# A change to a kernel

A Trainium2 kernel in raw Bass. Each change is traced through the code before it is run; then its result is given, and at the end why.

## The inputs

From the reference program:

~~~python
D_MODEL = 1024
BATCH = 1
SEQ = 128
DEPTH = 1
DEC_BATCH = 1
DEC_SEQ = 512
PAST_LEN = 128
GRID_W = 64
RMS_EPS = 1e-6
S5_WIDTH = D_MODEL // 2
S5_GROUP = 16
S5_GROUPS = S5_WIDTH // S5_GROUP
S5_STATE = 64
HG_HEADS = 4
HG_DK = 128
HG_DV = (D_MODEL // 2) // HG_HEADS
HG_WIDTH = HG_HEADS * HG_DV
HG_KW = HG_HEADS * HG_DK
HG_CHUNK = 64
N_EXPERTS = 16
N_GROUPS = 4
EXPERTS_PER_GROUP = N_EXPERTS // N_GROUPS
TOP_K = 2
D_FF = D_MODEL
MOE_BLOCK = 128
IN_COLS = S5_WIDTH + 3 * HG_KW + 2 * HG_WIDTH + 2 * D_MODEL
IN_SPLITS = (S5_WIDTH, S5_WIDTH + HG_KW, S5_WIDTH + 2 * HG_KW, S5_WIDTH + 3 * HG_KW,
             S5_WIDTH + 3 * HG_KW + HG_WIDTH, S5_WIDTH + 3 * HG_KW + 2 * HG_WIDTH,
             S5_WIDTH + 3 * HG_KW + 2 * HG_WIDTH + D_MODEL)
kernel_name = 'hybrid_s5_hgrn2_moe_diffusion_step'
~~~

The reference program's inputs, by name, type and shape:

~~~text
x_prompt: float32 [1, 128, 1024]
x_sample: float32 [1, 512, 1024]
state_s5_re: float32 [1, 1, 2, 32, 64]
state_s5_im: float32 [1, 1, 2, 32, 64]
state_hg: float32 [1, 1, 2, 4, 128, 128]
c: float32 [1, 1024]
c_ctx: float32 [1024]
w_ada: float32 [1, 1024, 6144]
b_ada: float32 [1, 6144]
norm1_w: float32 [1, 1024]
norm2_w: float32 [1, 1024]
w_in: float32 [1, 1024, 5120]
s5_lam_re: float32 [1, 2, 32, 64]
s5_lam_im: float32 [1, 2, 32, 64]
s5_log_step: float32 [1, 2, 32]
s5_b_re: float32 [1, 32, 64, 16]
s5_b_im: float32 [1, 32, 64, 16]
s5_c_re: float32 [1, 32, 16, 64]
s5_c_im: float32 [1, 32, 16, 64]
s5_d: float32 [1, 32, 16]
s5_w_glu: float32 [1, 512, 512]
s5_b_glu: float32 [1, 512]
hg_lb_logits: float32 [1, 2, 512]
hg_norm_w: float32 [1, 512]
w_br_s5: float32 [1, 512, 1024]
w_br_hg: float32 [1, 512, 1024]
w_out: float32 [1, 1024, 1024]
router_w: float32 [1024, 16]
router_b: float32 [16]
moe_w_gate: float32 [1, 16, 1024, 1024]
moe_w_up: float32 [1, 16, 1024, 1024]
moe_w_down: float32 [1, 16, 1024, 1024]
norm_f_w: float32 [1024]
~~~

## The kernel

This version passes the check below. Parts that the changes do not touch are left out, as marked.

~~~python
import numpy as np
import concourse.bass as bass
from concourse import mybir
from contextlib import ExitStack
F32 = mybir.dt.float32
I32 = mybir.dt.int32
U8 = mybir.dt.uint8
ALU = mybir.AluOpType
ACT = mybir.ActivationFunctionType
AX = mybir.AxisListType
P = 128
D = 1024
KD = D // P
SAMPLE = 512
# ... lines 15 to 17 left out
CH = TOK // P
SCH = SAMPLE // P
EPS = 1e-6
BLK = 8
NB = TOK // BLK
SB = SAMPLE // BLK
PB = PROMPT // BLK
GROUPS, STATE, GC = 32, 64, 16
# ... lines 26 to 30 left out
HEADS = 4
LEVELS = 7
TINY = 2.0 ** -60
EXPERTS, EGROUPS, EPG = 16, 4, 4
MB = 64
OVER = (2 * TOK - EXPERTS) // MB
NBLK = EXPERTS + OVER
X_ROWS = (NBLK + 2) * MB
Y_ROWS = NBLK * MB
DFF = 1024
KF = DFF // P
# ... lines 42 to 48 left out
K_STEP = 10
SMALL = {}
_at = 0
# ... lines 52 to 58 stand in the diff
CONST = {"ident": (0, 128), "ones": (128, 128), "before": (256, 128), "reset_f": (384, 640), "reset_b": (1024, 640),
         "lower": (1664, 16), "eps": (1680, 1), "select": (1682, 2)}
CONST_COLS = 1696
def hybrid_step(nc, x_t, x_rows, pos_rows, small, const, masks, stream, w_out, norm_f, hg_state, router_w,
                w_gate, w_up, w_down, y_rows, s5_new, hg_new):
    ctx = ExitStack()
    with ctx:
        def sem(name):
            return ctx.enter_context(nc.semaphore(name))
        base = nc.sbuf_base
        base = (base + 63) // 64 * 64
        def at(name, offset, shape, dt=F32):
            return nc.alloc_sbuf_tensor_at(name, shape, dt, offset=base + offset)
# ... lines 72 to 101 left out
        ring0 = top[0]
# ... lines 103 to 150 left out
        diag = at("row_diag", qs0 + 33280, [P, 2, 512])
        a2_row = at("scale2_row", pool0, [P, 2, D])
        b2_row = at("shift2_row", pool0 + 8192, [P, 2, D])
        wo = at("w_out_sb", pool0 + 30720, [P, KD, D])
        xp = at("x_and_pos", pool0 + 63488, [P, 2, 2, D])
        x2 = at("x2", small_end, [P, CH, D])
# ... lines 157 to 168 stand in the diff
        ada_rows2 = [at(f"ada_rows2_{i}", pool0 + 51200 + 2048 * i, [P, GRP * P]) for i in range(3)]
        ada_rows2 += [ada_rows, ada_rows2[0]]
        rt = at("router_tiles", gone, [P, 24, CH * EXPERTS])
        rcmp = at("router_compare", gone + 24 * 320, [P, 2, CH * EXPERTS * EPG])
        rint = at("router_ints", gone + 24 * 320 + 2560, [P, 80], I32)
        rms2 = at("row_rms", gone + 24 * 320 + 2560 + 320, [P, 8 * CH])
        rw = at("router_w_sb", gone + 24 * 320 + 2560 + 512, [P, KD, EXPERTS])
        assert gone + 24 * 320 + 2560 + 512 + 512 <= small_end
        w_slot = [at(f"expert_w{s}", end - (s + 1) * 4096, [P, KD, P]) for s in range(3 * KF)]
        x_blk = at("x_block", qs0, [P, D])
        x_blk_t = at("x_block_t", qs0 + 4096, [P, KD, MB])
        act_t = at("act_t", qs0 + 8192, [P, KF, MB])
        y_blk = at("y_block", qs0 + 12288, [P, 512])
# ... lines 182 to 185 left out
        ps = ctx.enter_context(nc.psum_tensor("ps", [P, 8, 512], F32))
# ... lines 187 to 192 left out
        def bank(job):
            return ps[:, 6 + job % 2, :]
        u_dram = nc.dram_tensor("u_scratch", [4, P, BLK, NB], F32, kind="Internal").ap()
        g_dram = nc.dram_tensor("g_scratch", [GROUPS, GC, BLK, NB], F32, kind="Internal").ap()
        x_sorted = nc.dram_tensor("x_sorted", [X_ROWS, D], F32, kind="Internal").ap()
# ... lines 198 to 211 left out
        x_scattered = sem("x_scattered")
        gu_in = [sem(f"gu_in{s}") for s in range(KF)]
        dn_in = [sem(f"dn_in{s}") for s in range(KF)]
        route_ready = sem("route_ready")
# ... lines 216 to 222 left out
        act_took = sem("act_took")
        u_stored = sem("u_stored")
        u_loaded = sem("u_loaded")
        zeroed = sem("zeroed")
# ... lines 227 to 237 left out
        x_blk_in = sem("x_blk_in")
        y_copied = sem("y_copied")
        y_free = sem("y_free")
        xt_done = sem("xt_done")
        y_stored = sem("y_stored")
# ... lines 243 to 248 stand in the diff
        step_ready = sem("step_ready")
        lb_sub = sem("lb_sub")
        lb_exp = sem("lb_exp")
# ... lines 252 to 262 left out
        for_dve = sem("for_dve")
        node_ready = sem("node_ready")
        dve_took = sem("dve_took")
# ... lines 266 to 269 left out
        xt_copied = sem("xt_copied")
# ... lines 271 to 293 left out
        for name, count in (("ada1a", 3), ("ss1", 1), ("ada1b", 1), ("u", 4), ("v", 5), ("gt", 8), ("x", 8), ("ff", 4), ("fb_a", 2),
                            ("y", 4), ("fb_b", 2), ("q_a", 2), ("glu", 4), ("q_b", 2), ("ada2", 5), ("kt", 10), ("fill", 8), ("head", 9), ("gate", 12), ("h2t", 10)):
            A[name] = n
            n += count
# ... lines 298 to 304 stand in the diff
            a, m = SMALL[name]
            return sm[:, a:a + m]
        def con(name):
            a, m = CONST[name]
            return cst[:, a:a + m]
        def bc(ap, axis, m):
            shape = list(ap.shape)
            return ap.unsqueeze(axis).broadcast_to(tuple(shape[:axis] + [m] + shape[axis:]))
        ident, ones = con("ident"), con("ones")
        TOTAL, DEST = NBLK, NBLK + 1
        START = DEST + 2 * CH
        EXPERT = START + EXPERTS
        IN_MERGE = 12
        H2_JOBS = "T0 T1 L0 T2 L1 T3 L2 T4 L3 L4".split()
        def h2_job(kind, c):
            return A["h2t"] + H2_JOBS.index(kind + str(c))
# ... lines 321 to 326 left out
            return A["head"] + HEAD_JOBS.index(f"G{n}") if n < 4 else A["gate"] + n - 4
        def squares_job(c):
            return A["head"] + HEAD_JOBS.index(f"S{c}")
# ... lines 330 to 336 stand in the diff
            return A["fill"] + 2 * i
        def g_job(i):
            return A["fill"] + 2 * i + 1
        def node_job(s, c):
            return V["node"] + s * CH + c + min(4, (s + 1) // 3)
# ... lines 342 to 347 left out
        def _(sp):
            sp.dma_start(sm[:, :], small).then_inc(small_in, 16)
            sp.dma_start(x_tt[:, :, :], x_t).then_inc(x_in, 16)
            for s in range(RING):
                sp.dma_start(ring[:, s, :, :], stream[s, :, :, :]).then_inc(tile_in[s], 16)
                if s == 1:
                    sp.dma_start(cst[:, :], const).then_inc(const_in, 16)
            sp.dma_start(mask_f[:, :, :], masks).then_inc(masks_in, 16)
            with sp.Fori(1, TILES // RING) as i:
                for s in range(RING):
                    sp.wait_ge(tile_used, i * RING + (s - RING + 1))
                    sp.dma_start(ring[:, s, :, :], stream[bass.ds(i * RING + s, 1), :, :, :]
                                 .rearrange("a p k c -> p (a k) c")).then_inc(tile_in[s], 16)
            for t in range(TILES // RING * RING, TILES):
                sp.wait_ge(tile_used, t - RING + 1)
                sp.dma_start(ring[:, t % RING, :, :], stream[t, :, :, :]).then_inc(tile_in[t % RING], 16)
            sp.wait_ge(y_hg_ready, CH)
            sp.dma_start(wo[:, :, :], w_out).then_inc(wo_in, 16)
            sp.wait_ge(hg_out, 32)
            for c in range(2):
                sp.dma_start(xp[:, c, 0, :], x_rows[c, :, :]).then_inc(xp_in[c], 16)
                sp.dma_start(xp[:, c, 1, :], pos_rows[c, :, :]).then_inc(xp_in[c], 16)
            sp.wait_ge(tile_used, TILES)
            sp.dma_start(nf_row[:, :], norm_f[0:1, :].partition_broadcast(P)).then_inc(norm_f_in, 16)
            for c in range(2, CH):
                sp.wait_ge(x2_ready, c - 1)
                sp.dma_start(xp[:, c % 2, 0, :], x_rows[c, :, :]).then_inc(xp_in[c % 2], 16)
                if c < SCH:
                    sp.dma_start(xp[:, c % 2, 1, :], pos_rows[c, :, :]).then_inc(xp_in[c % 2], 16)
            sp.wait_ge(h2_ready, CH)
# ... lines 378 to 387 stand in the diff
                b = sp.value_load(rint[0:1, bass.ds(n + START, 1)], min_val=0, max_val=NBLK)
                e = sp.value_load(rint[0:1, bass.ds(n + EXPERT, 1)], min_val=0, max_val=EXPERTS - 1)
                for f in range(KF):
                    sp.wait_ge(gu_done, b * KF + (f + 1))
                    sp.dma_start(w_slot[3 * f][:, :, :], w_gate[bass.ds(e, 1), f, :, :, :]
                                 .rearrange("a p k c -> p (a k) c")).then_inc(gu_in[f], 16)
                    sp.dma_start(w_slot[3 * f + 1][:, :, :], w_up[bass.ds(e, 1), f, :, :, :]
                                 .rearrange("a p k c -> p (a k) c")).then_inc(gu_in[f], 16)
                for f in range(KF):
                    sp.wait_ge(down_done, b * KF + (f + 1))
                    sp.dma_start(w_slot[3 * f + 2][:, :, :], w_down[bass.ds(e, 1), f, :, :, :]
                                 .rearrange("a p k c -> p (a k) c")).then_inc(dn_in[f], 16)
            for c in range(CH):
                sp.wait_ge(fin_ready, c + 1)
                sp.dma_start(y_rows[c, :, :], fin[c][:, :]).then_inc(out_done, 16)
            sp.wait_ge(out_done, 16 * CH)
            sp.wait_ge(s5_out, 16)
# ... lines 405 to 412 left out
        ZEROED = 16 * ((X_ROWS + P - 1) // P + (OVER * MB + P - 1) // P - 2)
        @block.gpsimd
        def _(pool):
            steps = [0]
            def done(ins):
                steps[0] += 1
                ins.then_inc(pool_step, 1)
                pool.wait_ge(pool_step, steps[0])
# ... lines 421 to 423 left out
            pool.wait_ge(act_took, A["u"] + 4)
# ... lines 425 to 431 left out
            for r in range(0, X_ROWS, P):
                n = min(P, X_ROWS - r)
                pool.dma_start(x_sorted[r:r + n, :].rearrange("r (h d) -> r h d", h=2), bc(zero[0:n, :], 1, 2))\
                    .then_inc(zeroed, 16)
            for r in range(EXPERTS * MB, Y_ROWS, P):
                n = min(P, Y_ROWS - r)
                pool.dma_start(y_sorted[r:r + n, :].rearrange("r (h d) -> r h d", h=2), bc(zero[0:n, :], 1, 2))\
                    .then_inc(zeroed if r < Y_ROWS - 2 * P else y_stored, 16)
            pool.wait_ge(zeroed, ZEROED)
# ... lines 441 to 445 left out
            pool.wait_ge(act_took, A["y"] + 4)
# ... lines 447 to 461 left out
            pool.wait_ge(zeroed, ZEROED)
            pool.wait_ge(dest_ready, 1)
            pool.wait_ge(h2_ready, CH)
            for c in range(CH):
                for j in range(2):
                    pool.indirect_dma_start(out=x_sorted, out_offset=bass.IndirectOffsetOnAxis(ap=dest(c, j), axis=0),
                                            in_=h2[:, c, :], in_offset=None).then_inc(x_scattered, 16)
            pool.wait_ge(route_ready, 1)
            pool.sem_inc(y_copied, 1)
            blocks = pool.value_load(rint[0:1, TOTAL:TOTAL + 1], min_val=EXPERTS, max_val=NBLK)
            with pool.Fori(0, NBLK) as i:
                with pool.If(i < blocks):
# ... lines 474 to 476 left out
                    for half in range(2):
                        pool.dma_start(y_sorted[bass.ds(i * MB, MB), 512 * half:512 * half + 512],
                                       y_blk[MB * half:MB * half + MB, :]).then_inc(y_stored, 16)
                pool.nop()
            pool.wait_ge(y_stored, blocks * 32 + 32)
# ... lines 482 to 489 left out
        def _(act):
# ... lines 491 to 495 left out
            nc.scalar.activation(lt[:, 2, :], par("log_step"), ACT.Exp).then_inc(step_ready, 1)
            act.wait_ge(lb_sub, 1)
            nc.scalar.activation(lb[:, :], lb[:, :], ACT.Exp).then_inc(lb_exp, 1)
            def take(job, out, func, src=None, **kw):
                act.wait_ge(for_act, job + 1)
                nc.scalar.activation(out, pair(job) if src is None else src, func, **kw).then_inc(act_took, 1)
# ... lines 502 to 523 left out
            for m in range(4):
# ... lines 525 to 528 left out
                last.then_inc(act_took, 1)
# ... lines 530 to 532 left out
            for n in range(8):
                d, ri, half = n // 4, n // 2 % 2, n % 2
# ... lines 535 to 537 left out
            for n in range(8):
                d, ri, half = n // 4, n // 2 % 2, n % 2
                job = A["x"] + n
                c0 = d * 32 + ri * PAIRS + 8 * half
                src = pair(job).rearrange("p a (i b) -> p a i b", b=NB)
# ... lines 543 to 546 left out
                nc.scalar.activation(xh[:, SB + 1:NB + 1, c0:c0 + 8].rearrange("p s (a i) -> p a i s", a=2), two,
                                     ACT.Copy).then_inc(act_took, 1)
# ... lines 549 to 593 left out
            for n in range(10):
                d, c = divmod(n, CH)
                if n == CH:
                    act.wait_ge(for_dve, V["kv"] + 4)
                job = A["kt"] + n
                take(job, kd_t[:, c, :, :].rearrange("p h d -> p (h d)"), ACT.Copy, pair_flat(job)[:, 0, :])
            for n in range(len(STEPS)):
                exp_in_place(3 + n)
                if n % 3 == 1 and n < 12:
                    i = n // 3
                    act.wait_ge(for_dve, (V["ada2"] if i == 0 else end_job(i - 1)) + 1)
# ... lines 605 to 610 left out
            act.wait_ge(act_took, g_job(3) + 1)
            nc.scalar.activation(g_hg[:, :, :], g_hg[:, :, :], ACT.Silu).then_inc(g_ready, 1)
            def square_o(c):
                act.wait_ge(for_dve, V["o"] + c + 1)
                nc.scalar.activation(o_sq[:, c % 2, :, :], bank(V["o"] + c).rearrange("p (h t) -> p h t", h=HEADS),
                                     ACT.Square).then_inc(osq_ready, 1)
            def rstd_o(*chunks):
                for c in chunks:
                    if c >= 2:
                        act.wait_ge(dve_took, V["o"] + c - 1)
# ... lines 621 to 623 left out
                for c in chunks:
                    act.wait_ge(act_took, squares_job(c) + 1)
# ... lines 626 to 642 left out
            for n in range(4, 2 * KD):
                act.wait_ge(dve_took, br_job(n - 4, 1) + 1)
# ... lines 645 to 652 left out
            def take_h2(c):
                job = h2_job("T", c)
                act.wait_ge(for_act, job + 1)
                nc.scalar.activation(h2_t[c][:, :, :].rearrange("p (a k) t -> p a k t", a=2),
                                     pair_flat(job).rearrange("p a (k t) -> p a k t", t=P), ACT.Copy)\
                    .then_inc(act_took, 1)
# ... lines 659 to 672 left out
            take_logit(2)
            take_h2(4)
            take_logit(3)
# ... lines 676 to 692 stand in the diff
                        act.wait_ge(gu_done, i * KF + f + 1)
                        nc.scalar.activation(silu[:, f % 2, :], ps[:, f % 2, 0:MB], ACT.Silu).then_inc(silu_ready, 1)
                    act.wait_ge(xt_done, i + 2)
# ... lines 696 to 702 stand in the diff
                    .then_inc(fss_sum, 1)
                act.wait_ge(fss_sum, c + 1)
                nc.scalar.activation(rms2[:, 24 + c:25 + c], rms2[:, 16 + c:17 + c], ACT.Sqrt, scale=1.0 / D, bias=eps)\
                    .then_inc(fss_ready, 1)
        @block.vector
        def _(dve):
# ... lines 709 to 715 left out
            def done(ins):
                note(ins)
                settle()
            def took(ins, job):
                ins.then_inc(dve_took, 1)
                dve.wait_ge(dve_took, job + 1)
            def pos_add():
                xs = x_tt[:, :, 0:SAMPLE].rearrange("p k (r c) -> p k r c", c=64)
                row = bc(par("pos_row").rearrange("p (k r) -> p k r", r=8), 3, 64)
# ... lines 725 to 729 left out
            def norm2(c):
# ... lines 731 to 735 left out
                vec.tensor_tensor(h2[:, c, :], h2[:, c, :], b2_row[:, cv, :], ALU.add).then_inc(h2_ready, 1)
# ... lines 737 to 745 left out
            vec.tensor_tensor(lb[:, :], par("lb_logits"), par("lb_logits"), ALU.subtract).then_inc(lb_sub, 1)
# ... lines 747 to 815 left out
            def vectors(job, j0, count):
                dve.wait_ge(for_dve, job + 1)
                bias = bc(par("b_ada")[:, j0:j0 + count], 2, 2)
                src = bank(job)[:, 0:2 * count].rearrange("p (j v) -> p j v", v=2)
                took(vec.tensor_tensor(mod[:, j0:j0 + count, :], src, bias, ALU.add), job)
            dve.wait_ge(act_took, A["ss1"] + 1)
# ... lines 822 to 851 left out
            def take_kernels():
                for n in range(4):
                    job = V["k"] + n
                    dve.wait_ge(for_dve, job + 1)
                    src = bank(job).rearrange("p (j d c) -> p j d c", j=2, d=2)
# ... lines 857 to 883 left out
            dve.wait_ge(act_took, A["x"] + 8)
# ... lines 885 to 923 left out
            dve.wait_ge(act_took, A["ff"] + 4)
# ... lines 925 to 928 left out
            dve.wait_ge(act_took, fb_job(3) + 1)
# ... lines 930 to 933 left out
            for m in range(4):
                dve.wait_ge(act_took, A["glu"] + m + 1)
                out = y_s5[:, m, :].rearrange("p (b t) -> p t b", t=BLK)
                src = g_t[:, m, :].rearrange("p (t b) -> p t b", t=BLK)
                gate = sig_glu[:, :, :].rearrange("p a n -> p (a n)").rearrange("p (t b) -> p t b", t=BLK)
                vec.tensor_tensor(out, src, gate, ALU.mult).then_inc(glu_used, 1)
# ... lines 940 to 952 left out
            dve.wait_ge(act_took, q_job(3) + 1)
# ... lines 954 to 957 left out
            for n in range(8):
# ... lines 959 to 961 left out
                dve.wait_ge(for_dve, job + 1)
                src = bank(job).rearrange("p (h v) -> p h v", h=HEADS)
                if c == SCH:
                    last = vec.tensor_copy(st[:, d, SCH, :, :], src)
                else:
                    to = c + 1 if d == 0 else c - 1
# ... lines 968 to 974 left out
            def take_diag():
                for c in range(CH):
                    job = V["diag"] + c
                    dve.wait_ge(for_dve, job + 1)
                    took(vec.tensor_tensor(att[:, c, :, :], bank(job).rearrange("p (h t) -> p h t", h=HEADS),
                                           bc(ident, 1, HEADS), ALU.mult), job)
            def take_nodes(s):
                d, l = STEPS[s]
                dve.wait_ge(mask_ready, 1)
                half = (P // 2) >> l
# ... lines 985 to 987 left out
                for c in range(CH):
                    job = node_job(s, c)
                    dve.wait_ge(for_dve, job + 1)
                    of = mask[:, d * LEVELS + l, :].rearrange("p (n w c) -> p n w c", w=2, c=half)[:, :, side, :]
                    vec.copy_predicated(queries(att[:, c, :, :].rearrange("p h t -> p (h t)")), bc(of, 1, HEADS),
                                        queries(bank(job))).then_inc(dve_took, 1)
# ... lines 994 to 997 left out
            for s, (d, l) in enumerate(STEPS):
                half = (P // 2) >> l
# ... lines 1000 to 1026 left out
            dve.wait_ge(dve_took, V["o"])
# ... lines 1028 to 1037 left out
            for c in range(CH):
                job = V["o"] + c
                dve.wait_ge(rstd_ready, c + 1)
                dve.wait_ge(for_dve, job + 1)
                took(vec.tensor_tensor(o_sb[:, :, :], bank(job).rearrange("p (h t) -> p h t", h=HEADS),
                                       orms[:, c % 2, :, :], ALU.mult), job)
                for h in range(HEADS):
                    last = vec.scalar_tensor_tensor(y_hg[:, h, c * P:(c + 1) * P], o_sb[:, h, :],
                                                    par("hg_norm")[:, h:h + 1], g_hg[:, h, c * P:(c + 1) * P],
                                                    ALU.mult, ALU.mult)
                last.then_inc(y_hg_ready, 1)
                dve.wait_ge(y_hg_ready, c + 1)
            ROWS = ((g1_row, mod[:, 16:24, :]), (a2_row, scale2[:, :, :]), (b2_row, mod[:, 24:32, :]),
# ... lines 1051 to 1058 stand in the diff
                dve.wait_ge(for_dve, job + 1)
                took(vec.tensor_copy(ROWS[n // 4][0][:, n // 2 % 2, 512 * (n % 2):512 * (n % 2) + 512], bank(job)), job)
            make_diag(0)
            for m in range(KD):
                for w in range(2):
                    dve.wait_ge(act_took, gate_job(2 * m + w) + 1)
                    for a in range(2):
                        job = br_job(2 * m + w, a)
                        dve.wait_ge(for_dve, job + 1)
                        out = mtmp[:, a, :] if w == 0 else merged[:, m, a * HALF:(a + 1) * HALF]
                        took(vec.tensor_tensor(out, bank(job)[:, 0:HALF], gates[:, m % 2, w, a, :], ALU.mult), job)
                    n = 2 * m + w
                    if n < IN_MERGE:
# ... lines 1072 to 1077 stand in the diff
            for c in range(CH):
                cv = 0 if c < SCH else 1
                dve.wait_ge(xp_in[c % 2], 32 * (c // 2) + (32 if c < SCH else 16))
# ... lines 1081 to 1091 stand in the diff
            N_SC, N_SEL, N_RANK, N_GS, N_GR, N_M, N_W, N_D5, N_POS, N_CAR, N_CNT, N_OV, N_INC, N_OB, N_START, \
                N_AFTER, N_ROW, N_T1, N_T2, N_A, N_B = range(21)
            cmp1 = rcmp[:, 0, :].rearrange("p (g j k) -> p g j k", j=EPG, k=EPG)
# ... lines 1095 to 1124 left out
            dve.wait_ge(for_dve, job + 1)
            pre = bank(job)
            note(vec.tensor_copy(rt[:, N_T2, :], pre[:, 80:160]))
            took(vec.tensor_copy(rt[:, N_POS, :], pre[:, 0:80]), job)
            settle()
            for c in range(1, CH):
                if c == 1:
                    done(vec.tensor_copy(tile3(N_CAR)[:, 1, :], tile3(N_T2)[:, 0, :]))
                else:
                    done(vec.tensor_tensor(tile3(N_CAR)[:, c, :], tile3(N_CAR)[:, c - 1, :], tile3(N_T2)[:, c - 1, :],
# ... lines 1135 to 1140 stand in the diff
            done(vec.tensor_scalar(ov, cnt, 1.0 / MB, None, ALU.mult))
            done(vec.tensor_tensor(over, bc(ov, 2, more), bc(par("count")[:, 1:1 + more], 1, EXPERTS), ALU.is_gt))
            done(vec.tensor_reduce(ov, over, AX.X, ALU.add))
            place, key, turn = (rt[:, N_GR, 20 + 16 * j:36 + 16 * j] for j in range(3))
            ids = par("count")[:, 0:EXPERTS]
            sq1, sq2 = (rcmp[:, j, 0:EXPERTS * EXPERTS].rearrange("p (e o) -> p e o", e=EXPERTS) for j in range(2))
            done(vec.scalar_tensor_tensor(key, cnt, float(EXPERTS), ids, ALU.mult, ALU.add))
            done(vec.memset(key[:, 0:1], -1.0))
            done(vec.tensor_tensor(sq1, bc(key, 2, EXPERTS), bc(key, 1, EXPERTS), ALU.is_gt))
# ... lines 1150 to 1170 left out
            vec.tensor_copy(rint[:, DEST:DEST + 2 * CH], rt[:, N_D5, 0:10]).then_inc(dest_ready, 1)
            own = bc(par("count")[:, 0:NBLK], 2, EXPERTS)
            r1 = rcmp[:, :, :].rearrange("p a n -> p (a n)")[:, 0:NBLK * EXPERTS].rearrange("p (j e) -> p j e", j=NBLK)
            done(vec.tensor_tensor(r1, own, bc(after, 1, NBLK), ALU.is_ge))
            done(vec.tensor_reduce(rt[:, N_T1, 0:NBLK], r1, AX.X, ALU.add))
            note(vec.tensor_copy(rint[:, 0:NBLK], rt[:, N_T1, 0:NBLK]))
            done(vec.tensor_tensor(sq2, bc(ids, 2, EXPERTS), bc(place, 1, EXPERTS), ALU.is_equal))
            done(vec.tensor_tensor(sq1, sq2, bc(start, 1, EXPERTS), ALU.mult))
            note(vec.tensor_reduce(turn, sq1, AX.X, ALU.add))
            done(vec.tensor_tensor(sq2, sq2, bc(ids, 1, EXPERTS), ALU.mult))
            done(vec.tensor_reduce(key, sq2, AX.X, ALU.add))
            done(vec.tensor_reduce(ob[:, 0:1], after, AX.X, ALU.max))
            note(vec.tensor_copy(rint[:, TOTAL:TOTAL + 1], ob[:, 0:1]))
# ... lines 1184 to 1194 stand in the diff
            with dve.Fori(0, NBLK) as i:
                with dve.If(i < blocks):
                    for f in range(KF):
                        dve.wait_ge(silu_ready, i * KF + f + 1)
                        vec.tensor_tensor(act_t[:, f, :], silu[:, f % 2, :], ps[:, 2 + f % 2, 0:MB], ALU.mult)\
# ... lines 1200 to 1202 left out
                    vec.tensor_copy(y_blk[:, :], ps[:, 4, :]).then_inc(y_copied, 1)
# ... lines 1204 to 1215 left out
        def _(pe):
            mm = nc.tensor.matmul
            def act_bank(job):
                if job >= 3:
                    pe.wait_ge(act_took, job - 2)
            def dve_bank(job):
                if job >= 2:
                    pe.wait_ge(dve_took, job - 1)
# ... lines 1224 to 1257 left out
            def ada(job, t0, count):
                act_bank(job)
                for j in range(count):
                    w = tile(t0 + j)
                    for k in range(KD):
                        rows = slice(32 * (k % 4), 32 * (k % 4) + 32)
# ... lines 1264 to 1269 left out
            def select(job, raw, rows, j0, count):
                pe.wait_ge(act_took, raw + 1)
# ... lines 1272 to 1281 left out
            def outputs(c):
# ... lines 1283 to 1291 left out
                last.then_inc(for_dve, 1)
# ... lines 1293 to 1313 left out
            last.then_inc(for_dve, 1)
# ... lines 1315 to 1330 left out
            for n in range(8):
                d, ri, half = n // 4, n // 2 % 2, n % 2
# ... lines 1333 to 1340 left out
            pe.wait_ge(act_took, A["gt"] + 8)
            for n in range(8):
                d, ri, half = n // 4, n // 2 % 2, n % 2
# ... lines 1344 to 1353 left out
            for n in range(4):
# ... lines 1355 to 1357 left out
                for jj in range(2):
                    j = 4 * (n // 2) + 2 * jj + g2
                    rows = slice(g2 * STATE, (g2 + 1) * STATE)
# ... lines 1361 to 1370 left out
                last.then_inc(for_dve, 1)
# ... lines 1372 to 1377 left out
            for n in range(4):
# ... lines 1379 to 1386 left out
                for i in range(4):
                    pr = 4 * n + i
                    for ri in range(2):
                        for d in range(2):
                            col = d * 32 + ri * PAIRS + pr
                            for lo, hi in ((0, NB),) if d == 0 else ((0, SB), (SB, NB)):
                                for g2 in range(2):
                                    rows = slice(g2 * STATE, (g2 + 1) * STATE)
# ... lines 1395 to 1430 left out
            select(V["ada2"], A["ada2"] + 4, ada_rows2[4], 4 * GRP, ADA_MID - 4 * GRP).then_inc(for_dve, 1)
            for d in range(2):
# ... lines 1433 to 1442 left out
                pe.wait_ge(act_took, A["kt"] + (d + 1) * CH)
                for n, c in enumerate((0, 1, 2, SCH) if d == 0 else (3, 2, 1, SCH)):
# ... lines 1445 to 1449 left out
                    last.then_inc(for_dve, 1)
            pe.wait_ge(diag_ready, 1)
            for c in range(CH):
# ... lines 1453 to 1457 left out
                last.then_inc(for_dve, 1)
            for s in range(len(STEPS)):
                pe.wait_ge(node_ready, s + 1)
                x = node_x[s % 2]
                for c in range(CH):
# ... lines 1463 to 1469 left out
                    last.then_inc(for_dve, 1)
                i = s // 3
                if i < 4:
# ... lines 1473 to 1477 left out
                    if s % 3 == 1:
                        dve_bank(end_job(i))
                        select(end_job(i), raw3_job(i), ada_rows, 0, end_tiles(i)).then_inc(for_dve, 1)
# ... lines 1481 to 1498 left out
            head_squares(4)
            gate(3, (1,))
            def spread(n):
# ... lines 1502 to 1508 stand in the diff
                    if m >= 2:
                        gate(2 * m + w)
                    if m == 0 and w == 1:
                        pe.wait_ge(y_hg_ready, CH)
                    br = tile(T_MERGE + 3 * m + 1)
                    y = y_s5 if w == 0 else y_hg
                    for a in range(2):
                        job = br_job(2 * m + w, a)
# ... lines 1517 to 1522 left out
                        last.then_inc(for_dve, 1)
# ... lines 1524 to 1526 left out
            pe.wait_ge(for_dve, br_job(15, 1) + 1)
# ... lines 1528 to 1536 left out
            def logits(c):
                job = h2_job("L", c)
                act_bank(job)
                pe.wait_ge(act_took, h2_job("T", c) + 1)
                for k in range(KD):
                    last = mm(pair_flat(job)[:, 0, 0:EXPERTS], h2_t[c][:, k, :], rw[:, k, :], start=(k == 0),
                              stop=(k == KD - 1))
                last.then_inc(for_act, 1)
            pe.wait_ge(rw_in, 16)
            pe.wait_ge(wo_in, 16)
# ... lines 1547 to 1559 stand in the diff
                    logits(0)
            turn_h2(2)
            logits(1)
            turn_h2(3)
# ... lines 1564 to 1566 left out
            logits(4)
            pe.wait_ge(sel_ready, 1)
            job = V["prefix"]
# ... lines 1570 to 1587 stand in the diff
                    pe.wait_ge(xt_copied, i + 1)
                    def down(f):
                        pe.wait_ge(prod_ready, i * KF + f + 1)
# ... lines 1591 to 1593 left out
                        for half in range(2):
                            last = mm(ps[MB * half:MB * half + MB, 4, :], act_t[:, f, :],
                                      w_slot[3 * f + 2][:, 4 * half:4 * half + 4, :].rearrange("p k c -> p (k c)"),
                                      start=(f == 0), stop=(f == KF - 1))
                        last.then_inc(down_done, 1)
                    for f in range(KF):
                        pe.wait_ge(gu_in[f], e * 32 + 32)
                        if f >= 2:
                            pe.wait_ge(prod_ready, i * KF + f - 1)
                        for w in range(2):
                            for k in range(KD):
                                for g in range(2):
                                    cols = slice(64 * g, 64 * g + 64)
                                    last = mm(ps[cols, 2 * w + f % 2, 0:MB], w_slot[3 * f + w][:, k, cols],
                                              x_blk_t[:, k, :], start=(k == 0), stop=(k == KD - 1))
# ... lines 1609 to 1615 stand in the diff
                pe.nop()
            pe.wait_ge(w_diag_ready, 1)
            for c in range(CH):
# ... lines 1619 to 1621 left out
                for half in range(2):
                    for j in range(2):
                        last = mm(ps[:, 2 * (c % 2) + half, :], w_diag[:, CH * j + c, :],
                                  got[2 * c + j][:, 512 * half:512 * half + 512], start=(j == 0), stop=(j == 1))
# ... lines 1626 to 1629 left out
def _constants():
# ... lines 1631 to 1643 left out
    for l in range(LEVELS):
        half = (P // 2) >> l
# ... lines 1646 to 1649 left out
def _positions():
# ... lines 1651 to 1655 left out
        return np.concatenate([np.sin(ang), np.cos(ang)], axis=-1).astype(np.float32)
    row, col = embed(SAMPLE // grid_w), embed(grid_w)
    full = np.concatenate([np.repeat(row, grid_w, axis=0), np.tile(col, (SAMPLE // grid_w, 1))], axis=-1)
    return row, col, full
def kernel(**inputs):
# ... lines 1661 to 1664 left out
    row, col, full = _positions()
# ... lines 1666 to 1671 left out
    def fill(name, x):
        at, n = SMALL[name]
        small[:, at:at + n] = x
# ... lines 1675 to 1686 left out
    fill("b_ada", a["b_ada"][0].reshape(48, P).T)
    fill("norm1", a["norm1_w"][0].reshape(KD, P).T)
    fill("norm2", a["norm2_w"][0].reshape(KD, P).T)
    fill("lb_logits", a["hg_lb_logits"][0].reshape(8, P).T)
    fill("hg_norm", a["hg_norm_w"][0].reshape(4, P).T)
    fill("b_glu", a["s5_b_glu"][0].reshape(4, P).T)
    sd = np.zeros((4, 32, 8), np.float32)
    sd[:, :GC, :] = a["s5_d"][0].reshape(4, 4, 2, GC).transpose(1, 3, 0, 2).reshape(4, GC, 8)
    fill("s5_d", sd.reshape(P, 8))
    fill("router_b", a["router_b"][None, :])
# ... lines 1697 to 1703 stand in the diff
    glu = glu.reshape(2, 2, P, 4, P).transpose(0, 2, 1, 3, 4).reshape(2, P, KD, P)
    br = np.concatenate([_tiles(a["w_br_s5"][0], KD), _tiles(a["w_br_hg"][0], KD)], axis=2)
    merge = np.stack([w_in[24:32], br, w_in[32:40]], axis=1).reshape(3 * KD, P, KD, P)
    fill_in = [x for i in range(4) for x in (ada[16 + ADA_MID + GRP * i:16 + ADA_MID + GRP * i + GRP], w_in[20 + i:21 + i])]
    stream = np.concatenate([ada[0:16], w_in[0:4], w_in[16:20], w_in[8:16], w_in[4:6], glu, w_in[6:8],
                             ada[16:16 + ADA_MID]] + fill_in + [merge], axis=0)
    def expert_cols(w):
        return np.ascontiguousarray(w.reshape(EXPERTS, KD, P, KF, P).transpose(0, 3, 2, 1, 4))
# ... lines 1712 to 1743 left out
~~~

## The check

Each version is built for the chip and then run in the instruction-level simulator with its race detector on. The run must end, and the outputs must be finite and agree with the reference within bounds. A version can fail by a data race, a semaphore race, a deadlock, NaN or inf, wrong values, a read of memory that it has not written, or a refusal by the build. The simulator fills memory that was never written with NaN and refuses most reads of bytes that still belong to an earlier tile.

## Change 1, to the kernel above

~~~diff
--- before.py
+++ after.py
@@ -52,7 +52,7 @@
 for _name, _n in (("lam_re", 32), ("lam_im", 32), ("log_step", 32), ("b_re", 256), ("b_im", 256), ("c_re", 256),
                   ("c_im", 256), ("h0", 64), ("cvec", 16), ("b_ada", 48), ("norm1", 8), ("norm2", 8),
                   ("lb_logits", 8), ("hg_norm", 4), ("b_glu", 4), ("s5_d", 8), ("router_b", 16),
-                  ("pos_row", 32), ("pos_col", 256), ("id16", 16), ("count", 48)):
+                  ("pos_row", 32), ("pos_col", 256), ("id16", 16), ("count", 64)):
     SMALL[_name] = (_at, _n)
     _at += _n
 SMALL_COLS = _at
@@ -157,12 +157,12 @@
         g2_row = at("gate2_row", ring0, [P, 2, D])
         nf_row = at("norm_f_row", ring0 + 8192, [P, D])
         g1_row = at("gate1_row", gone, [P, 2, D])
-        diag2 = at("row_diag2", ring0 + 12288, [P, 2, 512])
         h2 = at("h2", qs0 + 20480, [P, CH, D])
         h2_t = [at(f"h2_t{c}", ring0 + 12288 + 4096 * c if c < 3 else pool0 + 16384 + 4096 * (c - 3), [P, KD, P])
                 for c in range(CH)]
         zero = at("zero", end, [P, 512])
         w_diag = at("weight_diag", ring0 + 16384, [P, 2 * CH, P])
+        pick = at("first_tokens", ring0 + 21504, [P, CH, MB])
         ada_rows = at("ada_rows", end, [P, GRP * P])
         assert base + end + 2048 <= nc.sbuf_usable_end
         ada_rows1 = [at(f"ada_rows1_{i}", pool0 + 2048 * i, [P, GRP * P]) for i in range(4)]
@@ -243,6 +243,9 @@
         blocks_done = sem("blocks_done")
         got_in = [sem(f"got_in{s}") for s in range(CH)]
         w_diag_ready = sem("w_diag_ready")
+        pick_ready = sem("pick_ready")
+        picked = sem("picked")
+        pick_copied = sem("pick_copied")
         summed = sem("summed")
         sum_took = sem("sum_took")
         c_ready = sem("c_ready")
@@ -298,7 +301,7 @@
         n = 0
         V = {}
         for name, count in (("ada1", 1), ("k", 4), ("ada2", 1), ("kv", 8), ("diag", 5), ("node", 14 * CH + 4), ("o", 5),
-                            ("br", 44), ("wo", 10), ("prefix", 1), ("row", 4)):
+                            ("br", 44), ("wo", 14), ("prefix", 1)):
             V[name] = n
             n += count
         def par(name):
@@ -330,7 +333,9 @@
         def br_job(q, a):
             return V["br"] + 2 * q + min(q, IN_MERGE) + a
         def row_job(n):
-            return br_job(n, 2) if n < IN_MERGE else V["row"] + n - IN_MERGE
+            return br_job(n, 2) if n < IN_MERGE else V["wo"] + (2, 3, 6, 7)[n - IN_MERGE]
+        def wo_job(n):
+            return V["wo"] + n + 2 * min(2, n // 2)
         STEPS = [(d, l) for d in range(2) for l in range(LEVELS)]
         RAW1 = (A["ada1a"], A["ada1a"] + 1, A["ada1a"] + 2, A["ada1b"])
         def raw3_job(i):
@@ -378,10 +383,12 @@
             for f in range(KF):
                 if f == 5:
                     sp.wait_ge(act_took, h2_job("L", CH - 1) + 1)
+                sp.dma_start(w_slot[3 * f][:, :, :], w_gate[0, f, :, :, :]).then_inc(gu_in[f], 16)
+                sp.dma_start(w_slot[3 * f + 1][:, :, :], w_up[0, f, :, :, :]).then_inc(gu_in[f], 16)
                 if f == KF - 1:
                     sp.wait_ge(x_scattered, 16 * 2 * CH)
-                sp.dma_start(w_slot[3 * f][:, :, :], w_gate[0, f, :, :, :]).then_inc(gu_in[f], 16)
-                sp.dma_start(w_slot[3 * f + 1][:, :, :], w_up[0, f, :, :, :]).then_inc(gu_in[f], 16)
+                    sp.wait_ge(xt_done, 1)
+                    sp.dma_start(x_blk[0:MB, :], x_sorted[MB:2 * MB, :]).then_inc(x_blk_in, 16)
                 sp.dma_start(w_slot[3 * f + 2][:, :, :], w_down[0, f, :, :, :]).then_inc(dn_in[f], 16)
             sp.wait_ge(route_ready, 1)
             with sp.Fori(1, EXPERTS) as n:
@@ -676,17 +683,15 @@
             take_logit(4)
             act.wait_ge(act_took, h2_job("L", CH - 1) + 1)
             nc.scalar.activation(rt[:, 0, :], rt[:, 0, :], ACT.Sigmoid).then_inc(logit_in, 1)
-            act.wait_ge(route_ready, 1)
-            blocks = act.value_load(rint[0:1, TOTAL:TOTAL + 1], min_val=EXPERTS, max_val=NBLK)
             def copy_x():
                 nc.scalar.activation(x_blk_t[:, :, :].rearrange("p k t -> p (k t)"), ps[:, 6, :], ACT.Copy)\
                     .then_inc(xt_copied, 1)
-            act.wait_ge(x_scattered, 16 * 2 * CH)
-            act.wait_ge(zeroed, ZEROED)
-            act.dma_start(x_blk[0:MB, :], x_sorted[0:MB, :]).then_inc(x_blk_in, 16)
+            act.wait_ge(picked, 1)
+            nc.scalar.activation(y_blk[:, :], ps[:, 5, :], ACT.Copy).then_inc(pick_copied, 1)
             act.wait_ge(xt_done, 1)
             copy_x()
-            act.dma_start(x_blk[0:MB, :], x_sorted[MB:2 * MB, :]).then_inc(x_blk_in, 16)
+            act.wait_ge(route_ready, 1)
+            blocks = act.value_load(rint[0:1, TOTAL:TOTAL + 1], min_val=EXPERTS, max_val=NBLK)
             with act.Fori(0, NBLK) as i:
                 with act.If(i < blocks):
                     for f in range(KF):
@@ -696,7 +701,7 @@
                     copy_x()
                     act.dma_start(x_blk[0:MB, :], x_sorted[bass.ds(i * MB + 2 * MB, MB), :]).then_inc(x_blk_in, 16)
                 act.nop()
-            act.wait_ge(x_blk_in, blocks * 16 + 32)
+            act.wait_ge(x_blk_in, blocks * 16 + 16)
             for c in range(CH):
                 act.wait_ge(x3_ready, c + 1)
                 nc.scalar.activation(fsq[:, :], fin[c][:, :], ACT.Square, accum_out=rms2[:, 16 + c:17 + c])\
@@ -1051,8 +1056,7 @@
                     (g2_row, mod[:, 40:48, :]))
             def make_diag(n):
                 src = ROWS[n // 4][1][:, 4 * (n % 2):4 * (n % 2) + 4, n // 2 % 2]
-                to = diag if n < IN_MERGE else diag2
-                vec.tensor_tensor(to[:, n % 2, :].rearrange("p (k t) -> p k t", k=4), bc(ident, 1, 4), bc(src, 2, P),
+                vec.tensor_tensor(diag[:, n % 2, :].rearrange("p (k t) -> p k t", k=4), bc(ident, 1, 4), bc(src, 2, P),
                                   ALU.mult).then_inc(row_diag, 1)
             def take_row(n):
                 job = row_job(n)
@@ -1072,6 +1076,9 @@
                         take_row(n)
                         if n + 1 < IN_MERGE:
                             make_diag(n + 1)
+                    if n == 14:
+                        make_diag(IN_MERGE)
+                        make_diag(IN_MERGE + 1)
                 vec.tensor_tensor(merged[:, m, :], merged[:, m, :], mtmp[:, :, :].rearrange("p a t -> p (a t)"),
                                   ALU.add).then_inc(merged_ready, 1)
                 dve.wait_ge(merged_ready, m + 1)
@@ -1081,11 +1088,16 @@
                 if c < SCH:
                     done(vec.tensor_tensor(xp[:, c % 2, 0, :], xp[:, c % 2, 0, :], xp[:, c % 2, 1, :], ALU.add))
                 for half in range(2):
-                    job = V["wo"] + 2 * c + half
+                    job = wo_job(2 * c + half)
                     cols = slice(512 * half, 512 * half + 512)
                     dve.wait_ge(for_dve, job + 1)
                     took(vec.tensor_tensor(x2[:, c, cols], bank(job), g1_row[:, cv, cols], ALU.mult), job)
                 vec.tensor_tensor(x2[:, c, :], x2[:, c, :], xp[:, c % 2, 0, :], ALU.add).then_inc(x2_ready, 1)
+                if c < 2:
+                    for n in range(IN_MERGE + 2 * c, IN_MERGE + 2 * c + 2):
+                        take_row(n)
+                        if n + 2 < 16:
+                            make_diag(n + 2)
                 norm2(c)
             def tile3(n, m=EXPERTS):
                 return rt[:, n, 0:CH * m].rearrange("p (c e) -> p c e", c=CH)
@@ -1135,6 +1147,10 @@
                                            ALU.add))
             note(vec.tensor_tensor(rt[:, N_CNT, 0:16], tile3(N_CAR)[:, CH - 1, :], tile3(N_T2)[:, CH - 1, :], ALU.add))
             done(vec.tensor_tensor(tile3(N_POS)[:, 1:, :], tile3(N_POS)[:, 1:, :], tile3(N_CAR)[:, 1:, :], ALU.add))
+            done(vec.tensor_scalar(rt[:, N_D5, 10:15], tile3(N_M)[:, :, 0], -float(MB), float(MB), ALU.mult, ALU.add))
+            done(vec.tensor_tensor(rt[:, N_D5, 10:15], rt[:, N_D5, 10:15], tile3(N_POS)[:, :, 0], ALU.add))
+            vec.tensor_tensor(pick[:, :, :], bc(par("count")[:, 0:MB], 1, CH), bc(rt[:, N_D5, 10:15], 2, MB),
+                              ALU.is_equal).then_inc(pick_ready, 1)
             cnt, ov, inc, ob, start, after = (rt[:, n, 0:16] for n in (N_CNT, N_OV, N_INC, N_OB, N_START, N_AFTER))
             more = TOK // MB - 1
             over = rcmp[:, 0, 0:EXPERTS * more].rearrange("p (e j) -> p e j", e=EXPERTS)
@@ -1184,11 +1200,6 @@
             note(vec.tensor_copy(rint[:, EXPERT:EXPERT + EXPERTS], key))
             done(vec.tensor_scalar(rint[:, START:START + EXPERTS], turn, -1.0, None, ALU.add))
             vec.nop().then_inc(route_ready, 1)
-            make_diag(IN_MERGE)
-            for n in range(IN_MERGE, 16):
-                if n + 1 < 16:
-                    make_diag(n + 1)
-                take_row(n)
             vec.tensor_tensor(w_diag[:, :, :], bc(ident, 1, 2 * CH), bc(rt[:, N_GS, 20:30], 2, P), ALU.mult)\
                 .then_inc(w_diag_ready, 1)
             blocks = dve.value_load(rint[0:1, TOTAL:TOTAL + 1], min_val=EXPERTS, max_val=NBLK)
@@ -1502,7 +1513,7 @@
                 job = row_job(n)
                 pe.wait_ge(row_diag, n + 1)
                 dve_bank(job)
-                mm(bank(job), ones, (diag if n < IN_MERGE else diag2)[:, n % 2, :], start=True, stop=True).then_inc(for_dve, 1)
+                mm(bank(job), ones, diag[:, n % 2, :], start=True, stop=True).then_inc(for_dve, 1)
             pe.wait_ge(y_s5_ready, 1)
             for m in range(KD):
                 for w in range(2):
@@ -1547,13 +1558,16 @@
             pe.wait_ge(merged_ready, KD)
             for c in range(CH):
                 for half in range(2):
-                    job = V["wo"] + 2 * c + half
+                    job = wo_job(2 * c + half)
                     dve_bank(job)
                     for k in range(KD):
                         last = mm(bank(job), merged[:, k, c * P:(c + 1) * P], wo[:, k, 512 * half:512 * half + 512],
                                   start=(k == 0), stop=(k == KD - 1))
                     last.then_inc(for_dve, 1)
-                if c == 2:
+                if c < 2:
+                    spread(IN_MERGE + 2 * c)
+                    spread(IN_MERGE + 2 * c + 1)
+                elif c == 2:
                     turn_h2(0)
                 elif c == 3:
                     turn_h2(1)
@@ -1570,18 +1584,27 @@
             dve_bank(job)
             mm(bank(job)[:, 0:80], con("before"), rt[:, 5, :], start=True, stop=True)
             mm(bank(job)[:, 80:160], ones, rt[:, 5, :], start=True, stop=True).then_inc(for_dve, 1)
-            for n in range(IN_MERGE, 16):
-                spread(n)
+            pe.wait_ge(pick_ready, 1)
+            pe.wait_ge(dve_took, V["prefix"])
+            pe.wait_ge(act_took, h2_job("L", CH - 1) + 1)
+            for c in range(CH):
+                for half in range(2):
+                    last = mm(ps[MB * half:MB * half + MB, 5, :], pick[:, c, :], h2[:, c, 512 * half:512 * half + 512],
+                              start=(c == 0), stop=(c == CH - 1))
+            last.then_inc(picked, 1)
+            pe.wait_ge(pick_copied, 1)
+            for k in range(KD):
+                rows = slice(MB * (k // 4), MB * (k // 4) + MB)
+                last = nc.tensor.transpose(ps[:, 6, k * MB:(k + 1) * MB], y_blk[rows, k % 4 * P:k % 4 * P + P],
+                                           ident[rows, rows])
+            last.then_inc(xt_done, 1)
             pe.wait_ge(route_ready, 1)
-            pe.wait_ge(dve_took, row_job(15) + 1)
             blocks = pe.value_load(rint[0:1, TOTAL:TOTAL + 1], min_val=EXPERTS, max_val=NBLK)
             def transpose_x():
                 for k in range(KD):
                     last = nc.tensor.transpose(ps[:, 6, k * MB:(k + 1) * MB], x_blk[0:MB, k * P:(k + 1) * P],
                                                ident[0:MB, 0:MB])
                 last.then_inc(xt_done, 1)
-            pe.wait_ge(x_blk_in, 16)
-            transpose_x()
             with pe.Fori(0, NBLK) as i:
                 with pe.If(i < blocks):
                     e = pe.value_load(rint[0:1, bass.ds(i, 1)], min_val=0, max_val=EXPERTS - 1)
@@ -1609,7 +1632,7 @@
                         last.then_inc(gu_done, 1)
                     for f in range(KF):
                         if f == KF // 2:
-                            pe.wait_ge(x_blk_in, i * 16 + 32)
+                            pe.wait_ge(x_blk_in, i * 16 + 16)
                         down(f)
                         if f == KF // 2:
                             transpose_x()
@@ -1697,7 +1720,7 @@
     fill("pos_row", row.T.reshape(4, P, 8).transpose(1, 0, 2).reshape(P, 32))
     fill("pos_col", col.T.reshape(4, P, 64).transpose(1, 0, 2).reshape(P, 256))
     fill("id16", np.tile(np.concatenate([np.eye(GC), np.zeros((GC, GC))]), (4, 1)))
-    fill("count", np.arange(48)[None, :])
+    fill("count", np.arange(64)[None, :])
     ada = _tiles(a["w_ada"][0], 48)
     w_in = _tiles(a["w_in"][0], 40)
     glu = _tiles(a["s5_w_glu"][0], 4)
~~~

### Trace

1. The hunks, in order.
- `SMALL["count"]` grows from 48 to 64 columns; the host fill becomes `np.arange(64)`.
- `diag2` is removed; `pick` `[P, CH, MB]` is added at `ring0 + 21504`.
- New semaphores `pick_ready`, `picked`, `pick_copied`.
- `V["wo"]` has 14 jobs, `V["row"]` is gone; `row_job` and the new `wo_job` interleave; banks 6 and 7.
- SP: last gate/up loads move above the `x_scattered` wait; SP loads `x_blk` after `xt_done` 1.
- ACT: copies `ps[:, 5, :]` to `y_blk`; two `x_blk` loads and three waits change; final `x_blk_in` is `blocks * 16 + 16`.
- DVE: `make_diag` always writes `diag`; rows 12 to 15 move into the merge and `wo` loops; `rt[:, N_D5, 10:15]` and `pick` are written.
- PE: `spread(12..15)` move; selection matmuls into bank 5; eight transposes from `y_blk` into bank 6; `x_blk_in` wait lowered by 16.

2. Job numbers. With W = `V["wo"]`, `wo_job(0..9)` gives W+0, 1, 4, 5, 8, 9, 10, 11, 12, 13, and `row_job(12..15)` gives W+2, 3, 6, 7. All 14 numbers are used once. PE issues wo 0, 1, `spread(12)`, `spread(13)`, wo 2, 3, `spread(14)`, `spread(15)`; DVE takes them in that order, so `for_dve` and `dve_took` count up one by one. `V["prefix"]` is W+14.

3. Is `diag` overwritten before PE has read it? `make_diag(12)` and `(13)` run at n = 14 of the merge. Slot 0 last held diag 10 and slot 1 diag 11; `take_row(10)` and `take_row(11)` waited on `for_dve` for those jobs, which the reading matmul increments. `make_diag(14)` follows `take_row(12)`, `make_diag(15)` follows `take_row(13)`, each freeing its slot the same way. `row_diag` reaches 13, 14, 15, 16 in order, matching `pe.wait_ge(row_diag, n + 1)`. `diag` covers `qs0 + 33280` to 37376, inside `h2` (`qs0 + 20480`, 4096 bytes a chunk): chunk 3 spans 32768 to 36864, chunk 4 starts at 36864. `norm2(3)` comes after `take_row(15)` at c = 1, which orders those writes behind PE's last read.

4. Is `g2_row` at `ring0` written while the ring is still read? `take_row(12)` waits on job W+2, which PE issues after `pe.wait_ge(for_dve, br_job(15, 1) + 1)` and `merged_ready` 8. The gate matmuls are left out. `g2_row` ends at `ring0 + 8192`, where `nf_row` begins, so the two are disjoint.

5. `pick` occupies `ring0 + 21504` to 22784 (5 × 64 × 4 = 1280 bytes). `w_diag` spans 16384 to 21504, adjacent. `h2_t[2]` spans 20480 to 24576 and is read by `logits(2)`. DVE writes `pick` after `dve.wait_ge(for_dve, job + 1)` for the prefix job, a PE matmul issued after `logits(4)`; that wait orders it. Columns 10:15 of `N_D5` are written by the first new `tensor_scalar` under `done`, and `count` now holds 64 values. A token routed to expert 0 gets its position; any other gets at least 64 and matches no column. Unmatched rows of the product are zero.

6. Selection matmuls into bank 5. Half 0 writes partitions 0 to 63, half 1 partitions 64 to 127, each with `start` at c = 0. These are different quadrants, so neither start clears the other's bits, and all 128 × 512 values are written before ACT's copy behind `picked`. The earlier reader of bank 5 is an ACT job through `pair_flat`, covered by `pe.wait_ge(act_took, h2_job("L", CH - 1) + 1)`. `h2` is complete because `turn_h2` preceded; its body is left out.

7. `x_blk_in` counts. SP's load gives 16; ACT's trip i gives 16(i + 2). PE's trip 0 waits for 16, trip 1 for 32, the last trip `blocks - 1` for `blocks * 16`. ACT's trip-0 load follows `xt_done` 2, which follows PE's wait for 16, so only one load is in flight and no other increment can meet the wait. The final total is `blocks * 16 + 16`, as written. ACT's dropped `x_scattered` and `zeroed` waits are inherited: SP waits on `x_scattered` 160, and Pool waits on `zeroed` before scattering.

8. Do the moved loads of `w_slot[21]` and `w_slot[22]` overwrite `h2` while it is scattered or read by PE? The distance from `end` to `qs0` is left out. The two gate/up loads now follow only the `act_took` wait at f = 5; `w_slot[23]`, the lowest, still follows `x_scattered` and now `xt_done` 1. This stays open on the printed lines.

9. `y_blk` reuse. ACT writes it behind `picked`, PE reads it behind `pick_copied`. DVE's `tensor_copy(y_blk, ps[:, 4, :])` in trip 0 follows `silu_ready`, which follows ACT's `xt_done` 1 wait, so the transposes have finished reading.

10. Bank 6 against DVE. `bank(W+14)` is 6 or 7 by parity. `V["wo"]` = 1+4+1+8+5+74+5+44 = 142, so the prefix job is 156, bank 6. PE waits only `dve_took >= V["prefix"]`, not +1. But `pick_ready` is incremented after `took(...)` and `settle()` on the two copies out of `pre`, and PE waits on it first; that closes it.

11. The eight transposes. Running k:
- k = 0..3: `rows` 0:64, inputs `y_blk[0:64, ...]`, `ident[0:64, 0:64]`, outputs `ps[:, 6, 0:64]` to `ps[:, 6, 192:256]`.
- k = 4..7: `rows` 64:128, inputs `y_blk[64:128, ...]`, `ident[64:128, 64:128]`, outputs `ps[:, 6, 256:320]` to `ps[:, 6, 448:512]`.

Each is a matmul contracting over 64 partitions. The Trainium skill, "TensorE: Matmul & The Clock Gate", states that the row position of a tile comes from the operands' start partition and that matmuls in distinct row groups run concurrently. So k = 3 is row tile 0 and k = 4 is row tile 64. Both write all 128 partitions of bank 6. Does anything separate them? The loop has no wait; only `last.then_inc(xt_done, 1)` follows k = 7. The Trainium skill, "PSUM — Partial Sum Buffer", states that different row tiles may not access one bank at once, that software must synchronise them, and that such writes into one bank and quadrant raise a collision error; disjoint columns are not an exemption it gives. In-order start and completion does not stop the two writes overlapping in time. `transpose_x` uses rows 0:64 only, one row tile, and so never had this pair. The finding is a bank conflict between k = 3 and k = 4.

12. Weighing. Counts, job order and initial writes close in steps 2 to 7, 9 and 10, so no deadlock or semaphore fault is expected. Step 8 is a possible race resting on unprinted addresses, and of the same class. Step 11 is present on every schedule, since the two row tiles are issued back to back into bank 6. The forecast is a data race, a PSUM bank conflict among the new transposes.

Verdict before the run: it fails with a data race (chance of passing: 30 in 100).

### Result

The version failed with a data race.

~~~text
PsumBankConflict: PSUM bank conflict (core 0): PE WRITE(ps) and the earlier PE WRITE(ps) both use PSUM bank 6, partitions 0-31, and nothing orders them: the earlier instruction is PE instruction #2509 and engine PE is only synchronized with PE instructions through #2505. PSUM collision: two Tensor Engine matmuls from different row tiles (stationary operands at SBUF partitions 0 and 64, tiling mode 64x128) write the same PSUM bank quadrant (partitions 0-127 and 0-127) without ordering. The PE array runs different row tiles of one tiling mode concurrently; on trn2 this is NRT error 1004 (PSUM_COLLISION) at 4 or more fp32 columns per matmul and silently wrong sums at 1-2 columns.
Prior Instruction I-5804 :  PE Matmult out=[dt.float32@ps_set+3264:[[4096, 128], [1, 64]]] in=[dt.float32@constants_50_set:[[1696, 64], [1, 64]], dt.float32@y_block_167_set+384:[[512, 64], [1, 128]]] start_tensor_calc=True stop_tensor_calc=True is_transpose=True tile_size=(64, 128) tile_position=(0, 0) 
Current Instruction I-5805 :  PE Matmult out=[dt.float32@ps_set+3328:[[4096, 128], [1, 64]]] in=[dt.float32@constants_50_set+108608:[[1696, 64], [1, 64]], dt.float32@y_block_167_set+32768:[[512, 64], [1, 128]]] start_tensor_calc=True stop_tensor_calc=True is_transpose=True tile_size=(64, 128) tile_position=(64, 0) 
~~~

## Trying a fix

Step 11 found it: I-5804 is k = 3 (`y_block`+384, output 3264) and I-5805 is k = 4 (`y_block`+32768, output 3328), row tiles 0 and 64 in bank 6. PE must await k = 3's completion; a second `picked` increment supplies that without changing `xt_done` counts.

~~~diff
--- before.py
+++ after.py
@@ -1598,4 +1598,7 @@
                 last = nc.tensor.transpose(ps[:, 6, k * MB:(k + 1) * MB], y_blk[rows, k % 4 * P:k % 4 * P + P],
                                            ident[rows, rows])
+                if k == KD // 2 - 1:
+                    last.then_inc(picked, 1)
+                    pe.wait_ge(picked, 2)
             last.then_inc(xt_done, 1)
             pe.wait_ge(route_ready, 1)
~~~

PE now waits for k = 3 to complete before issuing k = 4, so the row tiles no longer overlap. The second `picked` increment follows PE's `pick_copied` wait, hence ACT's wait for 1, so it cannot race. Later bank 6 transposes follow `xt_done` 1 through SP's load. The chief risk is step 8: moved loads of `w_slot[21]` and `w_slot[22]` may overlap `h2`, on addresses left out. Chance of passing: 80 in 100.

The patched version passed the check.

The run confirms that a wait between k = 3 and k = 4 removes the reported conflict, and that neither the counts nor the moved loads fail the check; the patched version was not run on a chip. The patch cures the fault and gives up only the overlap between the transposes of the two row tiles. "PE must await k = 3's completion" is too strong: a separate PSUM bank for each row tile would also do.

## Why change 1 failed

The rule comes from the Trainium skill, "PSUM — Partial Sum Buffer": different row tiles may not use one bank at once, and software must synchronise them. Before the change `transpose_x`, with rows `0:MB` alone, kept every transpose of `x_blk` in one row tile.

A chip would be harmed too (not run): each transpose writes 64 fp32 columns, and that page reports error 1004 from 4 columns up.

The trace in hindsight. Step 11 decided it. Step 8 is false in "now follow only the `act_took` wait at f = 5": those loads also follow `sp.wait_ge(h2_ready, CH)`. Its doubt over `w_slot[21]` and `w_slot[22]` rested on left-out addresses. The patched version keeps those loads and its simulator run reports no race there. Step 10 holds: the patched version keeps the wait on `V["prefix"]` and passed. Steps 4 to 6 rested on left-out lines: the gate matmuls, the meaning of `N_M`, `pair` and `turn_h2`.

To carry over. When matmuls or PE transposes take operands from different start partitions (0 and 64 here), check whether their outputs share a PSUM bank and quadrant with no semaphore wait between them. Disjoint columns and issue order do not separate row tiles of one tiling mode; a wait on the earlier one's completion or separate banks do.
